# A change to a kernel

A Trainium2 kernel in raw Bass. Each change is traced through the code before it is run; then its result is given, and at the end why.

## The inputs

From the reference program:

~~~python
D_MODEL = 1024
BATCH = 1
SEQ = 1024
DEPTH = 2
N_A = max(1, DEPTH // 2)
N_B = DEPTH - N_A
D_CONV = D_MODEL
CONV_K = 3
N_HEADS = 16
HEAD_DIM = D_MODEL // N_HEADS
D_ATTN = N_HEADS * HEAD_DIM
Q_BLOCK = 128
EPS = 1e-6
DEPTH_2 = 1
CHUNK = 64
POOL_WINDOWS = (2, 4, 8, 16)
N_POOL_GROUPS = len(POOL_WINDOWS)
POOL_GROUP_DIM = D_MODEL // 8
POOL_DIM = N_POOL_GROUPS * POOL_GROUP_DIM
N_HEADS_2 = 8
HEAD_DIM_2 = D_MODEL // 16
V_HEAD_DIM = 2 * HEAD_DIM_2
QK_DIM = N_HEADS_2 * 2 * HEAD_DIM_2
V_DIM = N_HEADS_2 * V_HEAD_DIM
IN_DIM = POOL_DIM + 2 * QK_DIM + V_DIM
D_FF = 4 * D_MODEL
N_BRANCHES = 2
_drawn_inputs = setup_inputs
def setup_inputs(seed=0):
    out = dict(first_inputs(seed))
    for name, value in second_inputs(seed + 1).items():
        if name != "x":
            out[name + "_2"] = value
    return out
def setup_inputs(seed=0):
    import zlib
    import numpy as np
    out = dict(_drawn_inputs(seed))
    spreads = {}
    factors = {'a_mod_b': 3.24,
     'a_norm_g': 3.092,
     'kv_mod_b': 8.0,
     'kv_norm_g': 8.0,
     'b_mod_b': 7.354,
     'b_norm_g': 8.0,
     'g_k_2': 3.519,
     'g_sub_2': 2.973,
     'b_gate_2': 8.0,
     'pool_scale_2': 3.918}
    for name, (base, spread) in spreads.items():
        noise = np.random.default_rng([zlib.crc32(name.encode()), seed]).standard_normal(out[name].shape)
        drawn = base * np.exp(spread * noise) if base else spread * noise
        out[name] = __import__('jax').numpy.asarray(drawn.astype(out[name].dtype))
    for name, factor in factors.items():
        out[name] = (out[name] * factor).astype(out[name].dtype)
    return out
~~~

## The kernel

This version passes the check below. Parts that the changes do not touch are left out, as marked.

~~~python
from contextlib import ExitStack
import numpy as np
import concourse.bass as bass
from concourse import mybir
F32 = mybir.dt.float32
F32R = mybir.dt.float32r
ALU = mybir.AluOpType
ACT = mybir.ActivationFunctionType
AX_X = mybir.AxisListType.X
ds = bass.ds
P = 128
D = 1024
S = 1024
KT = D // P
ST = S // P
HALF = 512
# ... lines 17 to 19 left out
HD = 64
BIG = 2.0 ** 100
# ... lines 22 to 57 left out
_USES = (("ain", 16, 16, 0), ("aout", 4, 4, 0), ("kv", 8, 8, 8), ("qz", 0, 65, 64),
         ("bout", 4, 4, 0), ("pool", 2 - C_POOL % 2, 2 - (C_POOL + 1) % 2, 0), ("ga", 3, 2, 0), ("gp", 8, 8, 0),
         ("qkv2", 23 + GA_LATE, 1, 0), ("ab", 4, 4, 0), ("wo", 3 + C_WO % 2, 4 - C_WO % 2, 1), ("ff", 16, 16, 0))
# ... lines 61 to 67 left out
def out_pair(name, base, c):
    if name == "wo":
        return (2, 0) if c == 0 else ((base + c) % 2, (c - 1) // 2)
    return (base + c) % 2, c // 2
FILL = {name: KT * n for n, name in enumerate(("a", "kv", "qz", "y", "mix", "ab", "ffn"))}
# ... lines 73 to 76 left out
        self.eng, self.sem, self.n = eng, sem, 0
# ... lines 78 to 127 left out
def block_kernel(nc, xt, cb, vecs, consts, mods, wst, out):
    with ExitStack() as ctx:
        def sem(name):
            return ctx.enter_context(nc.semaphore(name))
        at = [nc.sbuf_base]
        def place(name, cols, dt=F32, where=at):
            where[0] = (where[0] + 127) // 128 * 128
            t = nc.alloc_sbuf_tensor_at(name, [P, cols], dt, offset=where[0])
            where[0] += cols * 4
            assert where[0] <= nc.sbuf_usable_end, (name, where[0] - nc.sbuf_usable_end)
            return t
        X_AT = at[0]
        X = place("X", KT * S)
        at[0] = (at[0] + 127) // 128 * 128
        HH = place("HH", KT * S, F32R)
        HL_AT = at[0]
        HL = place("HL", KT * S, F32R)
        WR0 = place("WR0", D)
        WR0_AT = at[0] - 4 * D
        WH = [place(f"WH{i}", D, F32R) for i in range(2)]
        WH_AT = [at[0] - 8 * D, at[0] - 4 * D]
        WL = [place(f"WL{i}", D, F32R) for i in range(2)]
        WL_AT = [at[0] - 8 * D, at[0] - 4 * D]
        VEC = place("VEC", NV)
        at[0] = (at[0] + 127) // 128 * 128
        MOD_AT = at[0]
        MOD = place("MOD", N_MODS)
# ... lines 155 to 162 stand in the diff
        EPSQ = place("EPSQ", 1)
        GFE = place("GFE", KT)
        NLAM = place("NLAM", 1)
        GQ8 = place("GQ8", 1)
        GS8 = place("GS8", 1)
        ATT0 = at[0]
        TMP, TMP_AT = [], []
        for i in range(5):
            cols = S + (0 if i in (2, 3) else PADW)
            TMP.append(place(f"TMP{i}", cols))
            TMP_AT.append(at[0] - 4 * cols)
        T = [t[:, 0:S] for t in TMP]
        TP = TMP[4][:, PADW:]
        SCR0 = at[0]
        CB = T[1]
        MRAW = nc.alloc_sbuf_tensor_at("MRAW", [P, 2 * KT * D], F32, offset=(SCR0 + 127) // 128 * 128)
        MR = [T[0], nc.alloc_sbuf_tensor_at("MR1", [P, D], F32, offset=(SCR0 + 127) // 128 * 128 + 4 * S * 7)[:, :]]
        XSQ = nc.alloc_sbuf_tensor_at("XSQ", [P, KT * S], F32, offset=HL_AT)
        WR1 = nc.alloc_sbuf_tensor_at("WR1", [P, D], F32, offset=HL_AT - 4 * S)
        AE = [nc.alloc_sbuf_tensor_at(f"AE{i}", [P, S], F32, offset=(SCR0 + 127) // 128 * 128 + 4 * S * (6 + i)) for i in range(2)]
        WR3 = nc.alloc_sbuf_tensor_at("WR3", [P, D], F32, offset=(SCR0 + 127) // 128 * 128 + 4 * S)
# ... lines 184 to 188 left out
        VS = place("VS", S, F32, r)
        VST = place("VST", S, F32, r)
        r = [SCR0]
        YPH = place("YPH", 4 * S, F32R, r)
        YPL = place("YPL", 4 * S, F32R, r)
        MXH = place("MXH", 4 * S, F32R, r)
        MXL = place("MXL", 4 * S, F32R, r)
        RS2 = nc.alloc_sbuf_tensor_at("RS2", [P, S], F32, offset=SCR0 + 7 * 4 * S)
        r = [ATT0]
        bQH, bQL = ([place(f"b{n}{i}", S, F32R, r) for i in range(2)] for n in ("QH", "QL"))
        bZS = [place(f"bZS{i}", S, F32, r) for i in range(2)]
        bB = [[place(f"bB{i}{h}", S, F32, r) for h in range(2)] for i in range(2)]
        bC = [place(f"bC{i}", S + 8, F32, r) for i in range(2)]
        bN = [place(f"bN{h}", S, F32, r) for h in range(2)]
# ... lines 203 to 208 stand in the diff
        dAT = [nc.alloc_sbuf_tensor_at(f"dAT{i}", [P, 2 * S], F32, offset=XAT + 8 * S * i) for i in range(2)]
        bAT = [[nc.alloc_sbuf_tensor_at(f"bAT{i}{h}", [P, 2 * S], F32, offset=XAT + 8 * S * (2 * i + h)) for h in range(2)]
               for i in range(2)]
        r = [ATT0]
# ... lines 213 to 219 stand in the diff
        dV, dVR = ([place(f"d{n}{i}", S, F32, r) for i in range(2)] for n in ("V", "VR"))
        GAS = [nc.alloc_sbuf_tensor_at(f"GAS{i}", [P, S], F32, offset=ATT + (8 + 2 * i) * 4 * S) for i in range(2)]
        raw_at = [[ATT + (2 * n + i) * 4 * S for i in range(2)] for n in (1, 3)]
        dQR, dKR = ([nc.alloc_sbuf_tensor_at(f"d{n}{i}", [P, S], F32, offset=a[i]) for i in range(2)]
                         for n, a in zip(("QR", "KR"), raw_at))
        dSQ, dRS, dP1 = (place("d" + n, S, F32, r) for n in ("SQ", "RS", "P1"))
        dOT = [place(f"dOT{i}", S, F32, r) for i in range(2)]
        dP0 = [place(f"dP0{i}", S, F32, r) for i in range(2)]
        dBIAS = [place(f"dBIAS{i}", S, F32, r) for i in range(2)]
        def at_bytes(name, offset, cols, dt=F32):
            return nc.alloc_sbuf_tensor_at(name, [P, cols], dt, offset=offset)
        U_RAW = [[kt_at(XAT, 4 * i + m) for m in range(2)] for i in range(2)]
        U_RAW = [[at_bytes(f"uRAW{i}{m}", a, D) for m, a in enumerate(pair)] for i, pair in enumerate(U_RAW)]
        u_slots = (TMP_AT[0], kt_at(XAT, 2), kt_at(XAT, 3), WR0_AT, WH_AT[1], WL_AT[1], TMP_AT[2])
# ... lines 234 to 255 left out
        PS = ctx.enter_context(nc.psum_tensor("PS", [P, 8 * HALF], F32))
        PAIR = [PS[:, p * S:(p + 1) * S] for p in range(4)]
# ... lines 258 to 269 left out
        def turned_blocks(n, base=TB):
            return PS[:, base:base + n * P].rearrange("p (k q) -> p k q", q=P)
# ... lines 272 to 286 left out
        def up_bank(i):
            return PS[:, U_BANK[i] * HALF:(U_BANK[i] + 1) * HALF]
# ... lines 289 to 306 left out
        ld_c = sem("ld_c")
# ... lines 308 to 345 left out
        kv_kh = sem("kv_kh")
        kv_read = sem("kv_read")
        kv_raw_hi = sem("kv_raw_hi")
        kv_raw_lo = sem("kv_raw_lo")
        kv_raw_read = sem("kv_raw_read")
        v_first = sem("v_first")
        st_k = sem("st_k")
        st_v = sem("st_v")
        b_ld = sem("b_ld")
        b_sg = sem("b_sg")
        b_qh = sem("b_qh")
        b_s = sem("b_s")
        b_c = sem("b_c")
        b_dn = sem("b_dn")
# ... lines 360 to 365 stand in the diff
        b_av = sem("b_av")
        b_o = sem("b_o")
        b_st = sem("b_st")
        raw_hi = sem("raw_hi")
        raw_lo = sem("raw_lo")
        p_mx = sem("p_mx")
        p_last = sem("p_last")
        p_mh = sem("p_mh")
        p_ml = sem("p_ml")
        p_g = sem("p_g")
        p_yh = sem("p_yh")
        p_yl = sem("p_yl")
        gp_st = sem("gp_st")
        ga_st = sem("ga_st")
# ... lines 380 to 433 left out
        def _(sp):
# ... lines 435 to 445 left out
            sp.dma_start(VEC[:, :], vecs).then_inc(ld_c, 16)
            sp.dma_start(WR0[:, :], wst[0]).then_inc(ld_w, 16)
            sp.dma_start(WR1[:, :], wst[1]).then_inc(ld_w1, 16)
            for g in range(4):
                sp.dma_start(X[:, 2 * g * S:2 * (g + 1) * S], xt[:, 2 * g * S:2 * (g + 1) * S]).then_inc(ld_x[g], 16)
                if g == 0:
                    sp.dma_start(IDF[:, :], consts[:, K_ID:K_ID + P]).then_inc(ld_c, 16)
                    sp.dma_start(TRF[:, :], consts[:, K_TRI:K_TRI + P]).then_inc(ld_c, 16)
# ... lines 454 to 511 left out
            def operand_back(src, name, first=0, last=KT - 2):
                for k in range(first, last):
                    if k >= 4:
                        sp.wait_ge(f_lo, FILL[name] + k - 3)
                    sp.dma_start(STG[name][k % 4][:, :], src[k]).then_inc(back[k % 4], 16)
# ... lines 517 to 577 left out
            operand_back(y_d, "ab", 0, 4)
            for n in range(GA_LATE):
                if n < 2:
                    load_moved(C_AB + n)
                sp.wait_ge(free[0], USED["ab"][0] - GA_LATE + n + 1)
                sp.dma_start(g_a[GA_FIRST + n], GAS[n % 2][:, :]).then_inc(ga_late[n % 2], 16)
            operand_back(y_d, "ab", 4)
# ... lines 585 to 588 left out
            sp.wait_ge(f_lo, FILL["ab"] + KT - 2)
# ... lines 590 to 607 left out
            def load_down(t):
                e, m = t // PASS, t % PASS
                for n in range(2):
                    at = C_FF + e // 2 * 2 * KT + KT + 2 * m + n
                    cols = slice(e % 2 * HALF, (e % 2 + 1) * HALF)
# ... lines 613 to 694 left out
        def _(pe):
            def mm3(dst0, lh, ll, RH, RL, k, start, stop):
                for l, rr, a, z in ((lh, RH, start, False), (lh, RL, False, False), (ll, RH, False, stop)):
                    for q in (0, HALF):
                        last = pe.matmul(PS[:, dst0 + q:dst0 + q + HALF], l, rr[:, k * S + q:k * S + q + HALF],
                                         start=a, stop=z)
                return last
            def step(c, slot, pair, RH, RL, k, nk=KT, read=None):
# ... lines 703 to 705 left out
                b = slice(k * P, (k + 1) * P)
# ... lines 707 to 717 left out
            def two_chunks(c, slots, pairs, used, operand, RH=HH, RL=HL, between=None):
                pe.wait_ge(free[pairs[0]], used[0])
                for k in range(KT):
                    pe.wait_ge(operand[0], operand[1] + (k + 1))
                    step(c, slots[0], pairs[0], RH, RL, k)
                    if k == 1:
                        pe.wait_ge(free[pairs[1]], used[1])
                    if 1 <= k <= 5:
                        step(c + 1, slots[1], pairs[1], RH, RL, k - 1)
                for k in range(5, KT):
                    if k == KT - 1 and between:
                        between()
                    step(c + 1, slots[1], pairs[1], RH, RL, k)
            def chunks(name, base, n, RH, RL, operand=None, first=0):
                u = USED[name]
                with pe.Fori(first, n // 2) as i:
                    for m in range(2):
                        s = (base + m) % 2
                        chunk(2 * i + (base + m), s, s, i + u[s], RH, RL, operand=operand if m == 0 else None)
            def sum_squares(added, acc, dst=2 * S):
                pe.wait_ge(sq_added, added)
                for h in (0, HALF):
                    last = pe.matmul(PS[:, dst + h:dst + h + HALF], ONES[:, :], acc[:, h:h + HALF], start=True, stop=True)
                last.then_inc(ss, 1)
            pe.wait_ge(s_const, 1)
            for k in range(0, KT, 2):
                pe.wait_ge(sq_pair, k // 2 + 1)
                for h in (0, HALF):
                    last = pe.matmul(PS[:, 2 * S + h:2 * S + h + HALF], ONES[:, :], kt(XSQ, k)[:, h:h + HALF],
# ... lines 747 to 749 left out
            def input_chunks(j, first=False):
                if first:
# ... lines 752 to 755 left out
                    for k in range(KT):
                        pe.wait_ge(a_raw_lo, k + 1)
                        for m in range(2):
                            for half in (WH[m], WL[m]):
                                pe.matmul(PS[:, 3 * S + m * HALF:3 * S + m * HALF + 1], half[:, k * P:(k + 1) * P].bitcast(F32),
# ... lines 761 to 772 left out
            for k in range(KT):
                pe.wait_ge(kv_raw_lo, k + 1)
                if k == KT - 1:
                    for kk in range(KT):
                        for half in (WH[0], WL[0]):
                            pe.matmul(PS[:, 3 * S:3 * S + 1], half[:, kk * P:(kk + 1) * P].bitcast(F32),
# ... lines 779 to 783 left out
            def kv_chunks(i, first=False, final=False):
                def turn_values():
# ... lines 786 to 790 left out
                    for t in range(ST):
                        b = slice(t * P, (t + 1) * P)
                        last = pe.transpose(PS[:, 2 * S + t * P:2 * S + (t + 1) * P], VST[:, b], IDF[:, :])
# ... lines 794 to 809 left out
            def value_sum(t, n, V):
                for i, kb in enumerate((0, t, *range(1, t))):
                    r = 1 if kb == t else 0
                    last = pe.matmul(PS[:, OB + (2 * n + r) * P:OB + (2 * n + 2) * P], V[:, kb * P:(kb + 1) * P],
# ... lines 814 to 821 left out
            def attention_b(j, par, fill=True, first=False):
                def turn(t, h):
                    if t < 0 and first:
                        return
                    pe.wait_ge(b_a, 2 * ST * j + (2 * t + h + 1))
                    for g in range(len(GROUP_BLOCKS[t % ST])):
                        t0, h0, g0 = pair_group_two_back(t, h, g)
                        if not (first and t0 < 0):
                            pe.wait_ge(b_at[h0], NG * j + (group_index(t0) + g0 + 1))
                        base = turn_bank(t, h, g)
                        for n, kb in enumerate(blocks_of(t % ST, g)):
                            last = pe.transpose(PS[:, base + n * P:base + (n + 1) * P],
                                                bB[t % 2][h][:, kb * P:(kb + 1) * P], IDF[:, :])
                        last.then_inc(b_t, 1)
# ... lines 836 to 842 stand in the diff
                        for c0 in range(0, n, HALF):
# ... lines 844 to 855 stand in the diff
                    if not (first and t == 1):
                        pe.wait_ge(b_o, ST // 2 * j + (t - 1) // 2)
                    for h in range(2):
                        pe.wait_ge(b_at[h], NG * j + group_index(t + 1))
                    V, t = bV[par if t >= 0 else 1 - par], t % ST
                    o, end = value_bank(t)
                    for i, kb in enumerate((0, t, *range(1, t))):
                        r = 1 if kb == t else 0
                        for h in range(2):
                            last = pe.matmul(PS[h * HD:(h + 1) * HD, o + r * P:end], value_weights(V, kb, h),
                                             bAT[t // 2 % 2][h][:, (2 * kb + r) * P:(2 * kb + 2) * P],
                                             start=i == 0, stop=i == t)
                    last.then_inc(b_av, 1)
                k = 0
# ... lines 870 to 872 left out
                def steps(n):
                    nonlocal k
                    for _ in range(n):
                        half, i = k // (3 * KT), k % (3 * KT)
                        k += 1
                        ci, c0 = half // 2, half % 2 * HALF
                        c = 2 * j + (C_QZ + 1 + ci)
                        if i == 0:
# ... lines 881 to 884 left out
                            if c0 == 0:
                                weights(c)
                        l, rr = ((WH, HH), (WH, HL), (WL, HH))[i % 3]
                        kb = i // 3
                        last = pe.matmul(PS[:, 0:HALF], l[1 - ci][:, kb * P:(kb + 1) * P],
                                         rr[:, kb * S + c0:kb * S + c0 + HALF], start=i == 0, stop=i == 3 * KT - 1)
                        if i == 3 * KT - 1:
                            last.then_inc(chunk_done if c0 else b_dn, 1)
# ... lines 893 to 950 left out
            def group(g):
                b = slice(g * P, (g + 1) * P)
# ... lines 953 to 974 left out
            def group_sums(n, at=0):
                pe.wait_ge(d_sq, n)
                for h in (0, HALF):
                    last = pe.matmul(PS[:, at + h:at + h + HALF], dBD[:, :], dSQ[:, h:h + HALF], start=True, stop=True)
                last.then_inc(d_ss, 1)
            def turn_values(j, par):
                pe.wait_ge(d_v, j + 1)
                for t in range(ST):
                    b = slice(t * P, (t + 1) * P)
                    last = pe.transpose(PS[:, b], dVR[par][:, b], IDF[:, :])
                last.then_inc(d_vt, 1)
            def output_sums(n, at=OSUM):
                pe.wait_ge(d_sq, n)
                for h, o in enumerate(at):
                    last = pe.matmul(PS[:, o:o + HALF], ONES[:, :], dSQ[:, h * HALF:(h + 1) * HALF], start=True, stop=True)
# ... lines 990 to 1000 left out
            def attention_d(j, par, fill=True, first=False):
                used = 3 * j + (ud[0] + 1)
                def turn(s, g):
# ... lines 1004 to 1008 left out
                    for n, kb in enumerate(blocks_of(s % ST, g)):
                        last = pe.transpose(PS[:, TB + n * P:TB + (n + 1) * P], dP0[s % 2][:, kb * P:(kb + 1) * P], IDF[:, :])
                    last.then_inc(d_t, 1)
                def scores(s):
                    n = (s + 1) * P
                    q = slice(s * P, (s + 1) * P)
# ... lines 1015 to 1022 left out
                    for i, (l, rr) in enumerate(parts):
                        for c0 in range(0, n, HALF):
                            w = min(HALF, n - c0)
                            for m in range(2):
                                rows, base = slice(m * HD, (m + 1) * HD), (1 + m) * S
                                last = pe.matmul(PS[:, base + c0:base + c0 + w], l[par][rows, q], rr[par][rows, c0:c0 + w],
                                                 start=i == 0, stop=i == 2)
                                if i == 2 and c0 + w == n:
# ... lines 1031 to 1080 left out
                pe.wait_ge(free[0], USED["ab"][0])
                for kb in range(KT):
                    if kb == 2:
                        output_sums(3 * KT, OSUM_LAST)
                    pe.wait_ge(f_lo, FILL["ab"] + kb + 1)
# ... lines 1086 to 1095 left out
            u = USED["ab"]
# ... lines 1097 to 1109 left out
            def product(i, kps):
                for kp in kps:
                    w = slice(kp * P, (kp + 1) * P)
# ... lines 1113 to 1116 left out
            def half_squares(h):
                pe.matmul(PS[:, 7 * HALF:8 * HALF], ONES[:, :], T[1][:, h * HALF:(h + 1) * HALF],
# ... lines 1119 to 1155 left out
            def down_product(i, e):
                for kp in range(2):
                    w = slice(kp * P, (kp + 1) * P)
# ... lines 1159 to 1183 left out
        def _(act):
# ... lines 1185 to 1192 left out
            def load_ln():
                act.activation(SM[:, 15:16], EPSC[:, 0:1], ACT.Ln)
            def root(dst, src, tmp):
                links(act.activation(tmp, src, ACT.Ln, bias=EPSC[:, 0:1], scale=1.0 / D))
# ... lines 1197 to 1204 left out
            def operand_hi(name, k, own):
                if k < KT - 2:
                    times = (1 + (k % 4 < 2)) * (name == "ab") + k // 4 + 1
                    act.wait_ge(back[k % 4], 16 * times)
                src = STG[name][k % 4] if k < KT - 2 else own[k % 2]
# ... lines 1210 to 1229 left out
                    root(T[0], PAIR[2], TP)
            def first_input(k):
                if k < KT - 1:
                    act.wait_ge(a_raw_read, k + 1)
                if k == 2:
                    split_w(2, 0)
                if k == 3:
                    act.wait_ge(ld_w, 48)
                    act.wait_ge(chunk_done, 3)
                    act.activation(WH[1][:, :], WR3[:, :], ACT.Identity).then_inc(w_hi, 1)
                    for m in range(2):
                        ins = act.activation(SM[:, 12 + m:13 + m], PS[:, 3 * S + m * HALF:3 * S + m * HALF + 1], ACT.Identity)
                    ins.then_inc(a_shift, 1)
                    act.wait_ge(a_shift, 1)
# ... lines 1244 to 1252 stand in the diff
                    act.activation(T[2], PAIR[0], ACT.Identity).then_inc(free[0], 1)
                    split_w(4 * j + 2, 0)
                    split_w(4 * j + 3, 1)
                split_w(4 * j + 4, 0)
                act.wait_ge(chunk_done, 4 * j + 5)
                if first:
                    act.wait_ge(f_lo, FILL["a"] + KT)
                else:
                    act.wait_ge(free[1], 2 * j + 2)
                act.activation(T[2], PAIR[1], ACT.Sigmoid).then_inc(ain_sg, 1)
                split_w(4 * j + 5, 1)
                act.wait_ge(ain_y, j + 1)
                act.activation(kt(GH, j), T[3], ACT.Identity).then_inc(g_hi, 1)
            input_gates(0, first=True)
            with act.Fori(1, KT) as j:
                input_gates(j)
            def squares_of_new(name, base, operand=None):
                for c in range(KT):
                    s = (base + c) % 2
                    at, n = out_pair(name, base, c)
# ... lines 1273 to 1279 left out
                    split_w(base + c + 2, s)
# ... lines 1281 to 1288 left out
            def first_values(k):
# ... lines 1290 to 1292 left out
                if k == 4:
                    links(act.activation(SM[:, 12:13], PS[:, 3 * S:3 * S + 1], ACT.Identity))
# ... lines 1295 to 1333 left out
            def attention_b(j, par, fill=True, first=False):
# ... lines 1335 to 1344 left out
                def weigh(t, h):
                    n = (t + 1) * P
                    src = PS[:, (1 + h) * S:(1 + h) * S + n]
                    act.wait_ge(b_s, 2 * ST * j + (2 * t + h + 1))
                    if not (first and t == 0):
                        act.wait_ge(b_l[h], ST * j + t)
                    act.activation(bN[h][:, 0:n], src, ACT.Sigmoid, scale=-HD ** -0.5).then_inc(b_c, 1)
                    act.activation(bB[t % 2][h][:, 0:n], src, ACT.Sigmoid, scale=HD ** -0.5).then_inc(free[1 + h], 1)
                def evict(i):
                    cols = slice(i % 2 * HALF, (i % 2 + 1) * HALF)
# ... lines 1355 to 1358 left out
                    if i < 2:
                        if i == 0 and not first:
                            act.wait_ge(b_st, 16 * j)
                        act.activation(bZS[par][:, cols], PS[:, 0:HALF], ACT.Sigmoid).then_inc(b_dh, 1)
                    else:
                        act.activation(bQH[1 - par][:, cols], PS[:, 0:HALF], ACT.Identity).then_inc(b_dh, 1)
# ... lines 1365 to 1414 left out
            for g in range(1, 4):
# ... lines 1416 to 1421 left out
                else:
                    act.wait_ge(ss, 4)
                    links(act.activation(RS2[:, :], PAIR[2], ACT.Ln, bias=EPSC[:, 0:1], scale=1.0 / D))
# ... lines 1425 to 1455 left out
            def ln_d(n):
                act.wait_ge(d_ss, n)
                act.activation(dSQ[:, :], PAIR[0], ACT.Ln, bias=EPSC[:, 0:1], scale=1.0 / HD).then_inc(free[0], 1)
            def ln_outputs(n, at=OSUM):
                act.wait_ge(d_ss, n)
                for h, o in enumerate(at):
                    last = act.activation(dSQ[:, h * HALF:(h + 1) * HALF], PS[:, o:o + HALF], ACT.Ln,
                                          bias=EPSC[:, 0:1], scale=1.0 / P)
# ... lines 1464 to 1476 left out
            for n, (hi, raw) in enumerate(((dQH[0], dQR[0]), (dKH[0], dKR[0]))):
# ... lines 1478 to 1485 left out
                links(act.activation(dSQ[:, :], PAIR[2 + n], ACT.Ln, bias=EPSC[:, 0:1], scale=1.0 / HD))
# ... lines 1487 to 1497 left out
            def attention_d(j, par, fill=True, first=False):
# ... lines 1499 to 1562 left out
                if not fill:
                    stage_gate(2)
                    operand_hi("ab", 0, dOT)
# ... lines 1566 to 1568 left out
                    operand_hi("ab", 1, dOT)
# ... lines 1570 to 1572 left out
                    for k in range(2, 5):
                        operand_hi("ab", k, dOT)
                    ln_outputs(3 * KT, OSUM_LAST)
                    exp_d(3 * KT, d_lo, KT)
                    for k in range(5, KT - 1):
                        operand_hi("ab", k, dOT)
                    act.wait_ge(d_n, 3 * KT)
                    operand_hi("ab", KT - 1, dOT)
# ... lines 1581 to 1696 left out
            act.activation(TP[:, 0:HALF], PS[:, 7 * HALF:8 * HALF], ACT.Ln, bias=EPSC[:, 0:1], scale=1.0 / D).then_inc(ss_half, 1)
# ... lines 1698 to 1701 left out
            act.activation(TP[:, HALF:S], PS[:, 7 * HALF:8 * HALF], ACT.Ln, bias=EPSC[:, 0:1], scale=1.0 / D).then_inc(ss_half, 1)
# ... lines 1703 to 1739 left out
        def _(dve):
            links = Links(dve, dve_link)
            def mul_mul(dst, src, scalar, other):
                return dve.scalar_tensor_tensor(out=dst, in0=src, scalar=scalar, in1=other, op0=ALU.mult, op1=ALU.mult)
            def mul_add(dst, src, scalar, other):
                return dve.scalar_tensor_tensor(out=dst, in0=src, scalar=scalar, in1=other, op0=ALU.mult, op1=ALU.add)
            def low(dst, value, high):
                return dve.tensor_tensor(dst, value, high.bitcast(F32), ALU.subtract)
            def add_square(n, acc, src):
# ... lines 1749 to 1751 left out
                dve.tensor_tensor(acc, acc, src, ALU.add).then_inc(sq_added, 1)
            def fill_lo(name, n_rs, scale, shift=None, before=None):
                for k in range(KT + 1):
# ... lines 1755 to 1762 left out
                    if k:
# ... lines 1764 to 1768 left out
                        else:
                            lo = dve.scalar_tensor_tensor(out=kt(HL, k - 1), in0=tmp, scalar=col(MOD, shift + k - 1),
                                                          in1=hi, op0=ALU.add, op1=ALU.subtract)
                        lo.then_inc(f_lo, 1)
            def operand_lo(name, k, own):
                dve.wait_ge(f_hi, FILL[name] + k + 1)
                src = STG[name][k % 4] if k < KT - 2 else own[k % 2]
                low(kt(HL, k), src[:, :], kt(HH, k)).then_inc(f_lo, 1)
            def coefficients(a, g, c, done=False):
                ins = dve.scalar_tensor_tensor(out=COEF[:, c:c + KT], in0=MOD[:, a:a + KT], scalar=1.0,
                                               in1=VEC[:, _V[g]:_V[g] + KT], op0=ALU.add, op1=ALU.mult)
# ... lines 1780 to 1782 left out
            dve.memset(EPSC[:, :], EPS).then_inc(free[0], 1)
# ... lines 1784 to 1791 left out
            dve.tensor_tensor(CB, CB, TP, ALU.mult).then_inc(s_sc, 1)
            dve.wait_ge(s_sc, 1)
            def modulation(dst, weights):
                dve.tensor_tensor_reduce(out=weights, in0=weights, in1=CB, scale=1.0, scalar=0.0, op0=ALU.mult, op1=ALU.add,
                                         accum_out=dst).then_inc(mod_done, 1)
            def add_bias(lo, hi):
                dve.wait_ge(mod_done, hi)
                links(dve.tensor_tensor(MOD[:, lo:hi], MOD[:, lo:hi], VEC[:, _V["mod_b"] + lo:_V["mod_b"] + hi], ALU.add))
            dve.wait_ge(ld_c, 48)
            links(dve.tensor_scalar(GQ8[:, :], vec("gq"), HD ** -0.5, None, ALU.mult))
            links(dve.tensor_scalar(GS8[:, :], vec("gsub"), 1.0 - LAMBDA_INIT, None, ALU.mult))
            final_g = VEC[:, _V["final_g"]:_V["final_g"] + KT]
            links(dve.tensor_tensor(GFE[:, :], final_g, final_g, ALU.mult))
            dve.tensor_scalar(GFE[:, :], GFE[:, :], EPS, None, ALU.add).then_inc(gfe, 1)
            for k in range(0, KT, 2):
                dve.wait_ge(sq, k + 1)
                dve.tensor_tensor(kt(XSQ, k), kt(XSQ, k), kt(XSQ, k + 1), ALU.add).then_inc(sq_pair, 1)
            scale_b = MOD[:, KT:2 * KT]
            links(dve.tensor_scalar(scale_b, VEC[:, _V["mod_b"] + KT:_V["mod_b"] + 2 * KT], 1.0, None, ALU.add))
            def shift_and_scale(k):
# ... lines 1812 to 1815 left out
                dve.tensor_tensor(col(MOD, k), col(MOD, k), vec("mod_b", k), ALU.add)
                dve.scalar_tensor_tensor(out=col(COEF, k), in0=col(COEF, k), scalar=col(MOD, KT + k),
                                         in1=vec("a_g", k), op0=ALU.add, op1=ALU.mult).then_inc(a_coef, 1)
            def raw_low(k):
                dve.wait_ge(a_coef, k + 1)
                dve.wait_ge(a_raw_hi, k + 1)
                dve.scalar_tensor_tensor(out=kt(HL, k), in0=kt(X, k), scalar=col(COEF, k), in1=kt(HH, k).bitcast(F32),
                                         op0=ALU.mult, op1=ALU.subtract).then_inc(a_raw_lo, 1)
# ... lines 1824 to 1829 left out
            def first_input(k):
                if k == 2:
                    for m in range(2):
                        dve.wait_ge(chunk_done, C_AIN + m + 2)
                        dve.tensor_tensor(AE[m][:, :], PAIR[m], T[0], ALU.mult).then_inc(free[m], 1)
# ... lines 1835 to 1839 left out
            def input_products(j, first=False):
# ... lines 1841 to 1844 left out
                if first:
                    dve.wait_ge(a_shift, 1)
                    dve.wait_ge(ain_cu, 1)
                    dve.scalar_tensor_tensor(out=TP, in0=AE[0][:, :], scalar=SM[:, 12:13], in1=AE[1][:, :],
                                             op0=ALU.add, op1=ALU.mult).then_inc(ain_cu, 1)
                    dve.wait_ge(ain_cu, 2)
                else:
                    dve.wait_ge(chunk_done, 4 * j + 3)
                    dve.tensor_tensor(TP, PAIR[1], T[2], ALU.mult).then_inc(free[1], 1)
                    dve.wait_ge(free[1], 2 * j + 2)
                links(dve.tensor_scalar(T[3], TP, vec("conv", j + 2 * KT), None, ALU.mult))
# ... lines 1856 to 1860 left out
                dve.tensor_tensor(T[3], PAIR[0], T[3], ALU.mult).then_inc(free[0], 1)
# ... lines 1862 to 1866 left out
                dve.tensor_tensor(T[2], PAIR[1], T[2], ALU.mult).then_inc(free[1], 1)
                dve.wait_ge(free[0], 2 * j + 3)
                dve.wait_ge(free[1], 2 * j + 3)
                dve.tensor_tensor(T[3], T[3], T[2], ALU.mult).then_inc(ain_y, 1)
# ... lines 1871 to 1883 left out
            def new_residual(name, base, gate, operand=None):
                links(dve.memset(T[1], 0.0))
                for c in range(KT):
                    at, _ = out_pair(name, base, c)
                    dve.wait_ge(chunk_done, base + c + 2)
                    x = kt(X, c)
                    if gate is None:
                        dve.tensor_tensor(x, PAIR[at], x, ALU.add).then_inc(free[at], 1)
                    else:
                        mul_add(x, PAIR[at], col(MOD, gate + c), x).then_inc(free[at], 1)
                    if operand:
                        dve.wait_ge(f_hi, FILL["ffn"] + c + 1)
                        dve.scalar_tensor_tensor(out=kt(HL, c), in0=x, scalar=vec("ffn_g", c),
                                                 in1=kt(HH, c).bitcast(F32), op0=ALU.mult,
                                                 op1=ALU.subtract).then_inc(f_lo, 1)
                    add_square(SQ[name] + c, T[1], T[2 + c % 2])
                    if name == "aout":
                        dve.wait_ge(kv_raw_hi, c + 1)
                        dve.scalar_tensor_tensor(out=kt(HL, c), in0=x, scalar=col(COEF, KT + c), in1=kt(HH, c).bitcast(F32),
                                                 op0=ALU.mult, op1=ALU.subtract).then_inc(kv_raw_lo, 1)
            dve.wait_ge(mod_ready, 1)
            new_residual("aout", C_AOUT, 2 * KT)
            def first_scaled(k):
                if k == 3:
                    dve.wait_ge(chunk_done, C_KV + 2)
                    dve.tensor_tensor(VST[:, :], PAIR[0], T[0], ALU.mult).then_inc(free[0], 1)
            fill_lo("kv", 2, lambda k: col(COEF, KT + k), 3 * KT, before=first_scaled)
            def keys_lo(i):
                dve.wait_ge(kv_kh, i + 1)
                low(KSL[:, :], PAIR[1], KSH[:, :]).then_inc(free[1], 1)
            with dve.Fori(0, KT - 1) as i:
                keys_lo(i)
            fill_lo("qz", 2, lambda k: col(COEF, 2 * KT + k), 5 * KT, before=lambda k: keys_lo(KT - 1) if k == 4 else None)
            dve.wait_ge(f_lo, FILL["qz"] + KT)
            dve.wait_ge(st_k, KT * 32 + 32)
# ... lines 1919 to 1924 stand in the diff
            queries_lo(0, 0)
            dve.wait_ge(free[1], USED["qz"][1])
            def attention_b(j, par, fill=True, first=False):
                def turned(t):
                    if t < 0 and first:
                        return
                    if t % 2 == 0 and not (first and t < 4):
                        dve.wait_ge(b_av, ST // 2 * j + (t // 2 - 1))
                    for g in range(len(GROUP_BLOCKS[t % ST])):
                        bl = blocks_of(t % ST, g)
                        dve.wait_ge(b_t, NB * j + (pair_group(t, 1, g) + 1))
                        dve.tensor_copy(at_blocks(bAT[t // 2 % 2][1], t % 2, bl[0], bl[-1] + 1),
                                        turned_blocks(len(bl), turn_bank(t, 1, g))).then_inc(b_at[1], 1)
                def left(t, h):
                    n = (t + 1) * P
                    dve.wait_ge(b_c, 2 * ST * j + (2 * t + h + 1))
# ... lines 1941 to 1948 stand in the diff
                    b = slice((t % ST - 1) * P, (t % ST + 1) * P)
                    o, end = value_bank(t % ST)
                    y = bZS[par if t >= 0 else 1 - par][:, b]
                    if t == 1 or t == 5:
                        dve.wait_ge(b_df, 4 * j + (1 if t == 1 else 2))
                    dve.wait_ge(b_av, ST // 2 * j + (t + 1) // 2)
                    dve.tensor_tensor(y, PS[:, o:end], y, ALU.mult).then_inc(b_o, 1)
                def evict(i):
                    cols = slice(i % 2 * HALF, (i % 2 + 1) * HALF)
                    dve.wait_ge(b_dh, 4 * j + (i + 1))
                    if i < 2:
                        z = bZS[par][:, cols]
                        dve.tensor_tensor(z, PS[:, 0:HALF], z, ALU.mult).then_inc(b_df, 1)
                    else:
                        low(bQL[1 - par][:, cols], PS[:, 0:HALF], bQH[1 - par][:, cols]).then_inc(b_df, 1)
# ... lines 1964 to 1993 left out
            links(dve.tensor_tensor(COEF[:, 3 * KT:4 * KT], VEC[:, _V["final_g"]:_V["final_g"] + KT],
                                    VEC[:, _V["mix_g"]:_V["mix_g"] + KT], ALU.mult))
            dve.wait_ge(ld_xr, 16 * KT)
            for c in range(KT):
# ... lines 1998 to 2004 left out
                dve.scalar_tensor_tensor(out=kt(GL, c), in0=x, scalar=col(COEF, 3 * KT + c), in1=kt(GH, c).bitcast(F32),
                                         op0=ALU.mult, op1=ALU.subtract).then_inc(raw_lo, 1)
            dve.memset(TMP[4][:, 0:PADW], 0.0).then_inc(p_mx, 1)
            dve.wait_ge(sq_added, SQ["bout"] + 2 * KT)
            def first_pooled(k):
                if k == 2:
                    pair = C_POOL % 2
                    dve.wait_ge(chunk_done, C_POOL + 2)
                    dve.tensor_tensor(TP, PAIR[pair], T[0], ALU.mult).then_inc(free[pair], 1)
            fill_lo("mix", 3, lambda k: col(COEF, 3 * KT + k), before=first_pooled)
            links(dve.memset(TMP[1][:, 0:PADW], 0.0))
            for g, w in enumerate(POOL_W):
                c = C_POOL + g
                if g == 1:
                    dve.wait_ge(chunk_done, C_POOL + 3)
                    dve.tensor_tensor(TP, PAIR[c % 2], T[0], ALU.mult).then_inc(free[c % 2], 1)
# ... lines 2021 to 2027 left out
                while sh < w:
                    dst = TMP[1] if cur is not TMP[1] else TMP[0]
                    links(dve.tensor_tensor(dst[:, PADW:], cur[:, PADW:], cur[:, PADW - sh:PADW - sh + S], ALU.add))
                    cur, sh = dst, 2 * sh
                e = _V["edge"] + PADW * g
                links(dve.tensor_tensor(cur[:, PADW:2 * PADW], cur[:, PADW:2 * PADW], VEC[:, e:e + PADW], ALU.mult))
                dve.scalar_tensor_tensor(out=T[3], in0=cur[:, PADW:], scalar=1.0 / w, in1=TP,
                                         op0=ALU.mult, op1=ALU.subtract).then_inc(p_mx, 1)
# ... lines 2036 to 2041 left out
            for g in range(4):
                dve.wait_ge(p_yh, g + 1)
                dve.scalar_tensor_tensor(out=kt(YPL, g), in0=PAIR[GP_AT[g]], scalar=vec("pool_scale", g),
                                         in1=kt(YPH, g).bitcast(F32), op0=ALU.mult, op1=ALU.subtract).then_inc(p_yl, 1)
            s0, s1 = C_GP % 2, (C_GP + 1) % 2
            with dve.Fori(0, KT) as n:
                dve.wait_ge(free[s0], n + (USED["gp"][s0] + 1))
                dve.wait_ge(chunk_done, 2 * n + (C_GP + 3))
                dve.tensor_tensor(T[2], PAIR[s1], T[1], ALU.mult).then_inc(free[s1], 1)
                dve.wait_ge(gp_st, 16 * n + 16)
            dve.wait_ge(d_ld, 16)
            links(dve.tensor_tensor(dSQ[:, 0:HD], dRS[:, 0:HD], dRS[:, HD:2 * HD], ALU.mult))
            links(dve.tensor_tensor(dSQ[:, HD:2 * HD], dRS[:, 2 * HD:3 * HD], dRS[:, 3 * HD:4 * HD], ALU.mult))
# ... lines 2055 to 2058 left out
            dve.tensor_scalar(NLAM[:, :], NLAM[:, :], -LAMBDA_INIT, None, ALU.add).then_inc(d_lam, 1)
# ... lines 2060 to 2065 left out
            def negated(dst, src, bias, least):
                return dve.tensor_tensor_reduce(out=dst, in0=src, in1=bias, scale=-1.0, scalar=3.0e38, op0=ALU.add,
# ... lines 2068 to 2073 left out
            def attention_d(j, par, fill=True, first=False):
                nxt = 1 - par
                def outputs(s):
# ... lines 2077 to 2083 left out
                    dve.tensor_copy(dOT[par if s >= 0 else nxt][:, (t - 1) * P:(t + 1) * P], PS[:, o:o + 2 * P]).then_inc(d_o, 1)
                for s in range(ST):
# ... lines 2086 to 2093 left out
                    negated(dP1[:, 0:n], PS[:, 2 * S:2 * S + n], bias, SM[:, 3:4]).then_inc(d_max, 1)
                    negated(dP0[s % 2][:, 0:n], PS[:, S:S + n], bias, SM[:, 2:3]).then_inc(d_max, 1)
# ... lines 2096 to 2101 left out
                    links(dve.tensor_scalar(SM[:, 8:9], SM[:, 7:8], NLAM[:, 0:1], None, ALU.mult))
                    links(dve.tensor_scalar(dP1[:, 0:n], dP1[:, 0:n], SM[:, 8:9], None, ALU.mult))
# ... lines 2104 to 2116 left out
                if not fill:
                    operand_lo("ab", 0, dOT)
                    operand_lo("ab", 1, dOT)
                    outputs(ST - 1)
                    for k in range(2, KT - 1):
                        operand_lo("ab", k, dOT)
                    norm_d(dOT[par], GS8[:, 0:1], 3 * KT)
                    operand_lo("ab", KT - 1, dOT)
# ... lines 2125 to 2131 left out
            for n in range(KT):
# ... lines 2133 to 2138 left out
                dve.tensor_tensor(gate, PAIR[s], gate, ALU.mult).then_inc(free[s], 1)
                dve.wait_ge(free[s], USED["ab"][s] + n // 2 + 1)
                dve.tensor_tensor(part, part, gate, ALU.add).then_inc(ab_m, 1)
# ... lines 2142 to 2144 left out
            def add_new(c):
                at, _ = out_pair("wo", C_WO, c)
                dve.wait_ge(chunk_done, C_WO + c + 2)
                dve.tensor_tensor(kt(X, c), PAIR[at], kt(X, c), ALU.add).then_inc(free[at], 1)
# ... lines 2149 to 2199 left out
            def turn_hidden(n, first=False):
                lower, upper = slice(0, HALF), slice(HALF, S)
# ... lines 2202 to 2210 left out
            def down_sum(t, par, half, i, first=False):
# ... lines 2212 to 2215 left out
                if i == 2:
                    dve.wait_ge(ld_up[par], 32 * half + (16 * UPS + 32))
                    one, two, op = down_block(par, 1, 0), down_block(par, 1, 1), ALU.add
# ... lines 2219 to 2221 left out
            def relu_scaled(n, m):
                dve.scalar_tensor_tensor(out=UC[m][:, :], in0=UC[m][:, :], scalar=0.0, in1=TP,
                                         op0=ALU.max, op1=ALU.mult).then_inc(up_e, 1)
            def up_pair(n, first=False, second=False, last=False):
# ... lines 2226 to 2237 left out
                lower, upper = slice(0, HALF), slice(HALF, S)
# ... lines 2239 to 2244 left out
                dve.tensor_tensor(UC[0][:, lower], up_bank(1), P1C, ALU.add).then_inc(up_e, 1)
                fill(0)
                dve.wait_ge(up_p, 7 * n + 4)
                dve.tensor_tensor(U2, up_bank(3), P1C, ALU.add).then_inc(up_e, 1)
                dve.wait_ge(up_e, e + 2)
                dve.tensor_tensor(UC[0][:, upper], up_bank(2), U2, ALU.add).then_inc(up_e, 1)
# ... lines 2251 to 2253 left out
                dve.tensor_tensor(UC[0][:, upper], up_bank(4), UC[0][:, upper], ALU.add).then_inc(up_e, 1)
# ... lines 2255 to 2260 left out
                dve.tensor_tensor(U3, up_bank(5), U2, ALU.add).then_inc(up_e, 1)
# ... lines 2262 to 2264 left out
                dve.tensor_tensor(UC[1][:, upper], up_bank(2), U3, ALU.add).then_inc(up_e, 1)
                fill(3)
                dve.wait_ge(up_p, 7 * n + 7)
                dve.tensor_tensor(UC[1][:, lower], up_bank(6), U3, ALU.add).then_inc(up_e, 1)
# ... lines 2269 to 2278 left out
            def down_add(t, m, i, first=False):
# ... lines 2280 to 2282 left out
                else:
                    ins = dve.tensor_tensor(DM[m][i][:, :], up_bank(i), DM[m][i][:, :], ALU.add)
# ... lines 2285 to 2312 left out
            for m in range(PASS):
                t = DOWNS - PASS + m
                a = [x[:, :] for x in DM[m]]
                def add(i):
                    down_add(t, m, i)
                    dve.wait_ge(dn_e, 7 * t + i + 1)
                def both(dst, one, two):
                    return dve.tensor_tensor(dst, one, two, ALU.add)
                add(0)
                add(1)
                both(a[1], a[0], a[1]).then_inc(dn_o, 1)
                add(2)
                if m < PASS - 1:
                    down_sum(t + 1, (m + 1) % 2, (t + 1) // 2, 2)
                add(3)
                links(both(a[0], a[0], a[3]))
                links(both(a[3], a[0], a[2]))
                add(4)
                both(a[4], a[4], a[3]).then_inc(dn_o, 1)
                add(5)
# ... lines 2333 to 2336 left out
                add(6)
                both(a[6], a[6], a[0]).then_inc(dn_o, 1)
        @block.gpsimd
        def _(pool):
            def split_w(c, slot):
                pool.wait_ge(w_hi, c + 1)
                pool.tensor_tensor(WL[slot][:, :], WR0[:, :], WH[slot][:, :].bitcast(F32), ALU.subtract).then_inc(w_lo, 1)
            split_w(0, 0)
            pool.wait_ge(w_hi, 2)
            pool.tensor_tensor(WL[1][:, :], WR1[:, :], WH[1][:, :].bitcast(F32), ALU.subtract).then_inc(w_lo, 1)
            last = C_QZ + 2
            split_w(2, 0)
            pool.wait_ge(w_hi, 4)
            pool.tensor_tensor(WL[1][:, :], WR3[:, :], WH[1][:, :].bitcast(F32), ALU.subtract).then_inc(w_lo, 1)
            with pool.Fori(2, last // 2) as i:
                for m in range(2):
                    split_w(2 * i + m, m)
            u = USED["qz"]
# ... lines 2355 to 2364 stand in the diff
                    if t == 1:
                        split_w(2 * j + (C_QZ + 2), 0)
                    if t == (5 if fill else ST - 1):
                        split_w(2 * j + (C_QZ + 3), 1)
            attention_b(0, 0, first=True)
            with pool.Fori(0, (KT - 2) // 2) as i:
                for m in range(2):
                    attention_b(2 * i + (1 + m), 1 - m)
            attention_b(KT - 1, 1, fill=False)
            def splits(first, last):
                with pool.Fori(0, (last - first) // 2) as i:
                    for m in range(2):
                        split_w(2 * i + (first + m), (first + m) % 2)
                if (last - first) % 2:
                    split_w(last - 1, (last - 1) % 2)
            def halve_bias(par):
                pool.tensor_scalar(dBIAS[par][:, :], dBIAS[1 - par][:, :], 0.5, None, ALU.mult).then_inc(d_bias, 1)
# ... lines 2382 to 2398 left out
            def up_weights(n, par, first=False):
# ... lines 2400 to 2413 left out
                combine(2, a21, a22, ALU.add)
# ... lines 2415 to 2469 left out
def kernel(**inputs):
# ... lines 2471 to 2500 left out
    cb = np.broadcast_to(f["c"], (P, D))
# ... lines 2502 to 2522 left out
    consts[:, K_TRI:K_TRI + P] = np.where(k >= q, -BIG, 0.0)
    consts[:, K_BD:K_BD + P] = q // HD == k // HD
    consts[:, K_DIST:K_DIST + S] = np.where(np.floor_divide(rel, 64) <= q // 64, -np.abs(q - rel), -BIG)
# ... lines 2526 to 2535 left out
~~~

## The check

Each version is built for the chip and then run in the instruction-level simulator with its race detector on. The run must end, and the outputs must be finite and agree with the reference within bounds. A version can fail by a data race, a semaphore race, a deadlock, NaN or inf, wrong values, a read of memory that it has not written, or a refusal by the build. The simulator fills memory that was never written with NaN and refuses most reads of bytes that still belong to an earlier tile.

## Change 1, to the kernel above

~~~diff
--- before.py
+++ after.py
@@ -155,8 +155,7 @@
         COEF = place("COEF", 4 * KT + 32)
         IDF = place("IDF", P)
         TRF = place("TRF", P)
-        IDR = place("IDR", P, F32R)
-        TRIR = place("TRIR", P, F32R)
+        BELOW = place("BELOW", P)
         ONES = place("ONES", P)
         SM = place("SM", 16)
         EPSC = place("EPSC", 1)
@@ -203,6 +202,7 @@
         B_KV = r[0]
         bKH, bKL = ([place(f"b{n}{i}", S, F32R, r) for i in range(2)] for n in ("KH", "KL"))
         bV = [place(f"bV{i}", S, F32, r) for i in range(2)]
+        bM = place("bM", S, F32, r)
         XAT = (X_AT + 127) // 128 * 128
         def kt_at(base, k):
             return base + 4 * S * k
@@ -213,7 +213,8 @@
         slots = (ATT0 + 127) // 128 * 128
         STG = {name: [nc.alloc_sbuf_tensor_at(f"STG{name}{i}", [P, S], F32, offset=at + 4 * S * n)
                       for i, n in enumerate(places)]
-               for name, at, places in (("y", (B_KV + 127) // 128 * 128, (0, 2, 4, 6)), ("ab", slots, (0, 2, 4, 6)))}
+               for name, at, places in (("y", (B_KV + 127) // 128 * 128, (0, 2, 4)), ("ab", slots, (0, 2, 4, 6)))}
+        STG["y"].append(nc.alloc_sbuf_tensor_at("STGy3", [P, S], F32, offset=slots))
         r = [ATT0]
         ATT = (ATT0 + 127) // 128 * 128
         dQH, dQL, dKH, dKL = ([place(f"d{n}{i}", S, F32R, r) for i in range(2)] for n in ("QH", "QL", "KH", "KL"))
@@ -360,6 +361,7 @@
         b_dh = sem("b_dh")
         b_df = sem("b_df")
         b_a = sem("b_a")
+        b_m = sem("b_m")
         b_t = sem("b_t")
         b_l = [sem(f"b_l{h}") for h in range(2)]
         b_at = [sem(f"b_at{h}") for h in range(2)]
@@ -836,7 +838,6 @@
                 def scores(t):
                     n = (t + 1) * P
                     q = slice(t * P, (t + 1) * P)
-                    diag = slice(t * P, (t + 1) * P)
                     for h in range(2):
                         pe.wait_ge(free[1 + h], ST * j + (u[1 + h] + t))
                     for i, (l, rr) in enumerate(((bQH, bKH), (bQH, bKL), (bQL, bKH))):
@@ -844,12 +845,10 @@
                             w = min(HALF, n - c0)
                             for h in range(2):
                                 rows, base = slice(h * HD, (h + 1) * HD), (1 + h) * S
-                                pe.matmul(PS[:, base + c0:base + c0 + w], l[par][rows, q], rr[par][rows, c0:c0 + w],
-                                          start=i == 0, stop=i == 2 and c0 + w < n)
-                    for h in range(2):
-                        base = (1 + h) * S
-                        pe.matmul(PS[:, base + t * P:base + (t + 1) * P], IDR[:, :], TRIR[:, :],
-                                  start=False, stop=True).then_inc(b_s, 1)
+                                last = pe.matmul(PS[:, base + c0:base + c0 + w], l[par][rows, q], rr[par][rows, c0:c0 + w],
+                                                 start=i == 0, stop=i == 2)
+                                if i == 2 and c0 + w == n:
+                                    last.then_inc(b_s, 1)
                 def values(t):
                     if t < 0 and first:
                         return
@@ -1244,9 +1243,6 @@
                     act.wait_ge(free[1], 2)
                     act.activation(AE[1][:, :], AE[1][:, :], ACT.Identity, bias=SM[:, 13:14]).then_inc(ain_cu, 1)
             fill_hi("a", 0, before=first_input)
-            act.wait_ge(ld_c, 48)
-            act.activation(IDR[:, :], IDF[:, :], ACT.Identity)
-            act.activation(TRIR[:, :], TRF[:, :], ACT.Identity)
             def input_gates(j, first=False):
                 if not first:
                     act.wait_ge(chunk_done, 4 * j + 2)
@@ -1919,6 +1915,10 @@
             dve.wait_ge(st_v, KT * 16 + 16)
             for c in bC:
                 links(dve.memset(c[:, S:S + 1], 1.0))
+            links(dve.memset(bM[:, 0:S - P], 0.0))
+            links(dve.tensor_scalar(bM[:, S - P:S], TRF[:, :], -1.0 / BIG, None, ALU.mult))
+            dve.tensor_scalar(BELOW[:, :], TRF[:, :], 1.0 / BIG, 1.0, ALU.mult, ALU.add).then_inc(b_m, 1)
+            dve.wait_ge(b_m, 1)
             def queries_lo(j, par):
                 dve.wait_ge(b_qh, j + 1)
                 low(bQL[par][:, :], PAIR[3], bQH[par][:, :]).then_inc(free[1], 1)
@@ -1941,8 +1941,8 @@
                     if not (first and t == 0):
                         dve.wait_ge(b_a, 2 * ST * j + (2 * t + h - 1))
                     c = bN[h][:, 0:n][:, ::-1]
-                    dve.tensor_tensor_scan(bC[h][:, S - n:S][:, ::-1], c, EPSC[:, 0:1].broadcast_to([P, n]), 1.0,
-                                           ALU.mult, ALU.bypass).then_inc(b_l[h], 1)
+                    dve.tensor_tensor_scan(bC[h][:, S - n:S][:, ::-1], c, bM[:, S - n:S][:, ::-1], 1.0,
+                                           ALU.mult, ALU.max).then_inc(b_l[h], 1)
                 def outputs(t):
                     if t < 0 and first:
                         return
@@ -2355,10 +2355,14 @@
             def attention_b(j, par, fill=True, first=False):
                 if first:
                     pool.wait_ge(free[1], u[1])
+                    pool.wait_ge(b_m, 1)
                 for t in range(ST):
                     n = (t + 1) * P
                     for h in range(2):
                         pool.wait_ge(free[1 + h], ST * j + (u[1 + h] + t + 1))
+                        diag = bB[t % 2][h][:, t * P:n]
+                        pool.tensor_tensor(diag, diag, BELOW[:, :], ALU.mult).then_inc(b_m, 1)
+                        pool.wait_ge(b_m, 2 * ST * j + (2 * t + h + 2))
                         pool.wait_ge(b_l[h], ST * j + (t + 1))
                         b = bB[t % 2][h][:, 0:n]
                         pool.tensor_tensor(b, b, bC[h][:, S - n + 1:S + 1], ALU.mult).then_inc(b_a, 1)
~~~

### Trace

1. The hunks, in order.
 - Placement: IDR and TRIR (128 F32R columns each) go; BELOW (128 F32 columns) takes their place.
 - bM (S columns) is placed after bV.
 - STG["y"] keeps slots 0, 2, 4 and gets its fourth buffer at `slots`, the aligned ATT0.
 - Semaphore b_m is added.
 - PE `scores`: the IDR/TRIR matmuls go; b_s moves to the last score matmul per h.
 - ACT: a ld_c wait and two activations go.
 - DVE: bM and BELOW are set up; the scan takes bM with `max`.
 - Pool: a wait for b_m, and an in-place multiply of the diagonal block of bB by BELOW.

2. Space. The fixed part shrinks by 512 B. The b region holds 4 (Q) + 2 (ZS) + 4 (B) + 2 (C) + 2 (N) + 4 (K) + 2 (V) + 1 (bM) = 21 S-wide tiles. Each bC has S+8 columns, 4128 B rounded to 4224 B, so 256 B extra in total. The d region already places 8+4+3+2+2+2 = 21 S-wide tiles from the same base. The new end is that end plus 256 B minus 512 B (up to rounding), which is below what already fitted. The `place` assert holds.

3. The mask arithmetic. TRF is -BIG where k >= q and 0 elsewhere, BIG = 2^100. `-1.0 / BIG` gives bM = 1 where masked and zero elsewhere; `1.0 / BIG` then add 1.0 gives BELOW = 0 where masked and 1 elsewhere. Both products are exact powers of two. Partition orientation: the old product was identity.T @ TRIR, so TRF's partition is already q, as in the score tile.

4. Scan alignment. For t=0, n=128: bN[:, 0:128] pairs with bM[:, 896:1024], all mask. For t=3, n=512: bM[:, 512:1024]; columns 384..511 of bN pair with 896..1023. For t=7, n=1024: bN columns 896..1023 pair with the same mask, and 0..895 pair with the memset zeros. All three are reversed together. The state starts at 1.0; in a masked column state*c <= 1, so max with 1 returns exactly 1. Below the mask, max(state*c, 0) is the product. Formerly bN was sigmoid(huge) = 1 on masked entries, giving the same bC. Values match.

5. The weights. Formerly sigmoid(-huge) gave 0 in masked bB entries. Now bB is a finite sigmoid there and is multiplied by 0. `diag = bB[t % 2][h][:, t * P:n]` is 128 wide, equal to BELOW; the second multiply covers 0:n with bC shifted by one. Row 0 of t=0 becomes all zeros, as before. No infinity can enter, since a sigmoid is bounded.

6. PE scores. Does every h get one b_s? For n=128: c0=0, w=128, so at i=2 h=0 then h=1 increment. For n=640: c0=0 gives 512 != 640; c0=512 gives w=128 and both increment. For n=1024: the second bank increments. That is two per t and 16 per head, the counts `weigh` waits on (16j+2t+h+1). The Trainium skill, "TensorE: Matmul & The Clock Gate", states that matmuls complete in program order, so the h=0 increment also covers its first bank and the i=0,1 passes. The h=1 matmul that may still run writes base 2S, other banks than ACT's read at base S. The first matmul of each bank still has start=True and the last stop=True. Each bank is one accumulation group.

7. The removed ACT wait `ld_c, 48`. IDF is read by PE transposes in the kv phase. Is PE still behind the load? DVE executes `dve.wait_ge(ld_c, 48)` before its a_raw_lo increments, and PE waits for `a_raw_lo, k + 1` in the first input chunk. That chain closes it. DVE's own new read of TRF is behind the same wait.

8. DVE setup. The two bM writes go through `links`; its body is left out, but the printed chains `links(...memset)` then a read rely on it as write-then-wait. BELOW increments b_m and `dve.wait_ge(b_m, 1)` follows. The scans come later on DVE, so bM is complete. `tensor_scalar` takes (scalar, scalar, op, op), matching the form printed elsewhere with None.

9. b_m counts. DVE makes it 1. Pool in head 0 waits for 1 before any own increment. j=0, t=0, h=0: Pool raises it to 2 and waits for 2. t=3, h=1: its eighth increment gives 9, the wait asks 6+1+2 = 9. j=7, t=7, h=1: 1+128 = 129, asked 112+14+1+2 = 129. Could a Pool increment meet DVE's wait for 1? Pool's first increment needs free[1] above u[1], from ACT's sigmoid of head 0, whose scores need bQL from `queries_lo(0, 0)`, after DVE's wait. It cannot.

10. Pool hazards. The diagonal multiply follows the wait on free[1+h], which ACT's bB write increments. The full multiply follows the b_m wait, so the Pool write-then-read has a completion wait. PE's `turn` reads bB only after b_a, raised by the second multiply. ACT's rewrite of bB at t+2 was already ordered behind the second multiply; the diagonal one precedes it. The next scan on bC[h] waits on b_a as before. Pool waits for nothing that depends on its own later work, so no cycle appears. Operands are SBUF, F32, 128 partitions: legal on Pool.

11. bM's bytes. They start at ATT0 + 20S-tiles + 256 B, past SCR0, in memory shared with input scratch. DVE waits for st_k and st_v in full before the memset, so the K/V staging stores have finished. Earlier aout operands were consumed before DVE's chunk_done waits. Lines 184 to 188 leave the exact aliases unseen. The d region's second dBIAS overlaps bM but belongs to the later phase; its load line is left out.

12. STGy3 at ATT0 is bQH[0]. The old fourth slot, B_KV+6S, is now bM, hence the move. Last users of bQH[0]: head 6 (par 0) scores at passes i=0 and i=1. Head 7 uses par 1 and has fill=False, so nothing refills it. The call and its gate are left out, but SP issues k=0 into bKH[0] first in `operand_back`, and bKH[0] is last read in pass i=2 of the same head 6 scores. A gate that protects bKH[0] therefore covers bQH[0].

13. Does a later writer hit STGy3 before ACT and DVE read it? TMP[0] starts there. The bout residual loop touches TP, T[1], T[2], T[3]; TMP[1] begins past the S+PADW columns of TMP[0]. T[0] is written by a later root, after the bout products that need every y operand. Slot 3 is loaded only for k=3, since k runs to 5. No overlap.

14. Weighing. The arithmetic reproduces the old mask exactly and the counts close at first, middle and last trips. The riskiest new access is the DMA of y_b[3] into bQH[0], closed by the ordering of `operand_back` behind bKH[0]'s last read. The unseen aliases around bM leave some doubt. The forecast is that the version will pass.

Verdict before the run: it passes the check (chance of passing: 87 in 100).

### Result

The version passed the check. It also gave the right result on a Trainium2 chip.

## Why change 1 passed

A near version failed with a data race:

~~~text
RaceCondition: Single-core race (core 0)
WRITE(STGy3_124) without proper synchronization with prior op READ(bM_114) which is DVE instruction #594, but this WRITE is only synchronized with DVE instructions through #593. The current op is SDMA packets on HWDGE queue of SP (qSPDynamicHW) engines 0,1,2,3,4,5,6,7,8,9,10,11,12,13,14,15 (#211 on engine 0).
[cut]
~~~

From that version to this one:

~~~diff
--- before.py
+++ after.py
@@ -214,5 +214,6 @@
         STG = {name: [nc.alloc_sbuf_tensor_at(f"STG{name}{i}", [P, S], F32, offset=at + 4 * S * n)
                       for i, n in enumerate(places)]
-               for name, at, places in (("y", (B_KV + 127) // 128 * 128, (0, 2, 4, 6)), ("ab", slots, (0, 2, 4, 6)))}
+               for name, at, places in (("y", (B_KV + 127) // 128 * 128, (0, 2, 4)), ("ab", slots, (0, 2, 4, 6)))}
+        STG["y"].append(nc.alloc_sbuf_tensor_at("STGy3", [P, S], F32, offset=slots))
         r = [ATT0]
         ATT = (ATT0 + 127) // 128 * 128
~~~

The easiest place to break was the staging of the "y" operands over the score buffers. From `B_KV` the order is bKH0, bKH1, bKL0, bKL1, bV0, bV1, bM, so places 0, 2, 4 are the first-parity key and value buffers, and place 6 is exactly `bM`. Head 7 runs with par 1 and `fill=False`, so the first-parity key buffers are idle then, and so is bV0 once the `values` calls with t < 0, which take `bV[1 - par]`, have read it for head 6. `bM` is not: `tensor_tensor_scan` reads it in every head, up to t = 7 of head 7.

The near version kept `(0, 2, 4, 6)`. Its message names WRITE(STGy3) against READ(bM), DVE #594, with the write ordered only through #593. That #594 is one of head 7's scans is likely; the message does not say so.

The passing line `STG["y"].append(... offset=slots)` puts the fourth buffer on bQH[0]. Its last reads are head 6's scores, in passes i = 0 and 1, before the pass i = 2 that last reads bKH[0]. PE completes matmuls in program order, as the Trainium skill's TensorE page states, so ordering behind bKH[0]'s last read also covers bQH[0]. The gate itself is left out. The deciding rule, that a DMA may not overwrite bytes last read by an engine's instruction that it is not synchronized with, comes from the message.

The trace in hindsight. The forecast was right. Step 12 decided it: it saw that B_KV+6S "is now bM, hence the move" and traced bQH[0] to its last reads in head 6. It did not spell out that head 7's scans still read `bM`, which is what the near version's message shows. Recounted: 21 S-wide tiles plus 256 B, 16 b_s increments per head, and b_m at 9 and 129 all hold. Step 12 rested on an unseen `operand_back` call and gate, step 8 on the unseen body of `links`, and step 11 on unseen aliases. The pass shows no race at any of them in the simulator, and the separate chip run gave the right result.

To carry over. When a new long-lived constant is placed over bytes that a later phase reuses for DMA staging, compare its last reader with the last reader that the staging DMA waits for, and check the same for the buffer that staging is moved onto.
